# A change to a kernel

A Trainium2 kernel in Tile. Each change is traced through the code before it is run; then its result is given, and at the end why.

## The inputs

From the reference program:

~~~python
D_MODEL = 1024
BATCH = 1
SEQ = 512
DEPTH = 1
HEAD_DIM = 64
MIX_WIDTH = D_MODEL
N_HEADS_A = (MIX_WIDTH // 2) // HEAD_DIM
N_HEADS_B = (MIX_WIDTH // 2) // HEAD_DIM
D_NOPE = HEAD_DIM
D_ROPE = HEAD_DIM // 2
KV_RANK = 2 * HEAD_DIM
V_DIM = HEAD_DIM
IDX_HEADS = 8
IDX_DIM = HEAD_DIM
TOPK_MAX = 256
Q_BLOCK = 128
DILATED_PATTERNS = ((128, 1), (512, 4), (2048, 16))
CROSS_HEADS = 4
CROSS_HEAD_DIM = D_MODEL // CROSS_HEADS
MEM_TOKENS = 256
D_FF = 4 * D_MODEL
ROPE_THETA = 10000.0
NORM_EPS = 1e-6
IN_SIZES = (N_HEADS_A * D_NOPE,
            N_HEADS_A * D_ROPE,
            KV_RANK,
            D_ROPE,
            IDX_HEADS * IDX_DIM,
            IDX_DIM,
            IDX_HEADS,
            3 * N_HEADS_B * HEAD_DIM)
IN_COLS = 512 + 256 + 128 + 32 + 512 + 64 + 8 + 1536 if D_MODEL == 1024 else int(np.sum(IN_SIZES))
DEPTH_2 = 2
GRID_W = 64
CTX_LEN = 256
MIX_WIDTH_2 = D_MODEL
S5_WIDTH = (3 * MIX_WIDTH_2) // 4
S5_H = 16
S5_P = 64
CONV_K = 3
def setup_inputs(seed=0):
    out = dict(first_inputs(seed))
    for name, value in second_inputs(seed + 1).items():
        if name != "x":
            out[name + "_2"] = value
    return out
def setup_inputs(seed=0):
    import zlib
    import numpy as np
    out = dict(_drawn_inputs(seed))
    spreads = {}
    factors = {'norm_mix_g': 3.369,
     'kv_norm_g': 8.0,
     'norm_cross_g': 8.0,
     'norm_mem_g': 8.0,
     'norm_mlp_g': 3.66,
     'norm_final_g': 3.396,
     'ctx_2': 64.0,
     'c_ctx_2': 64.0,
     'norm_g_2': 8.0,
     'ada_b_2': 3.788,
     's5_lam_re_2': 64.0,
     's5_lam_im_2': 38.976,
     's5_log_step_2': 55.712,
     's5_b_re_2': 48.64,
     's5_b_im_2': 45.264,
     's5_c_re_2': 51.76,
     's5_c_im_2': 54.728,
     's5_d_2': 7.582,
     's5_glu_w_2': 2.945,
     's5_glu_b_2': 42.579,
     'pool_scale_2': 40.98,
     'final_g_2': 7.983}
    for name, (base, spread) in spreads.items():
        noise = np.random.default_rng([zlib.crc32(name.encode()), seed]).standard_normal(out[name].shape)
        drawn = base * np.exp(spread * noise) if base else spread * noise
        out[name] = __import__('jax').numpy.asarray(drawn.astype(out[name].dtype))
    for name, factor in factors.items():
        out[name] = (out[name] * factor).astype(out[name].dtype)
    return out
~~~

## The kernel

This version passes the check below. Parts that the changes do not touch are left out, as marked.

~~~python
import math
from itertools import chain
import numpy as np
import concourse.bass as bass
import concourse.tile as tile
from concourse import bacc, mybir
from concourse._compat import with_exitstack
from concourse.bass_utils import run_bass_kernel_spmd
from concourse.masks import make_identity
F32 = mybir.dt.float32
F32R = mybir.dt.float32r
AF = mybir.ActivationFunctionType
OP = mybir.AluOpType
AX = mybir.AxisListType
PSUM = bass.MemoryType.PSUM
S = 512
D = 1024
NB = S // 128
NEG = -1e30
TAKEN = -3e38
def shape_constants():
    f = np.float32
    c = {}
    def rope_tables(d):
        inv = np.power(f(10000.0), -np.arange(0, d, 2, dtype=f) / f(d)).astype(f)
        ang = (np.arange(S, dtype=f)[:, None] * inv[None, :]).astype(f)
        cos, sin = np.cos(ang), np.sin(ang)
        return np.concatenate([cos, cos], 1), np.concatenate([-sin, sin], 1)
    c64, s64 = rope_tables(64)
    c32, s32 = rope_tables(32)
    c["k_rope"] = np.ascontiguousarray(np.concatenate([c64, s64, c32, s32], 1).astype(f))
    p = np.arange(128)[:, None]
    j = np.arange(512)[None, :]
    rel = p + 384 - j
    mult = ((rel >= 0) & (rel <= 128)).astype(np.int64)
    mult += (rel >= 0) & (rel % 4 == 0)
    mult += (rel >= 0) & (rel % 16 == 0)
    with np.errstate(divide="ignore"):
        dm = np.where(mult > 0, 8.0 * np.log(np.maximum(mult, 1)), NEG)
    cm = np.where(rel >= 0, 0.0, NEG)
    c["k_masks"] = np.ascontiguousarray(np.concatenate([dm, cm], 1).astype(f))
    rr, cc = np.divmod(np.arange(S), 64)
    omega = np.power(f(10000.0), -np.arange(256, dtype=f) / f(256)).astype(f)
    ra = (rr.astype(f)[:, None] * omega).astype(f)
    ca = (cc.astype(f)[:, None] * omega).astype(f)
    c["k_pos"] = np.concatenate([np.sin(ra), np.cos(ra), np.sin(ca), np.cos(ca)], 1).astype(f)
    t = np.arange(S).reshape(64, 8).T.ravel()
    w = 2 * np.pi * (np.outer(t, np.arange(S // 2).reshape(32, 8).T.ravel()) % S) / S
    half = np.stack([np.cos(np.pi * t), 0 * t], 1)
    c["k_dft"] = np.concatenate([np.cos(w), half, np.sin(w)], 1).astype(f)
    j = np.arange(64)
    w = 2 * np.pi * (np.outer(j, j) % 64) / 64
    norm = 1.0 / math.sqrt(S * 64)
    eye2 = np.eye(2)
    c["k_chan"] = np.concatenate([np.kron(eye2, np.cos(w)) * norm, -np.kron(eye2, np.sin(w)) * norm], 1).astype(f)
    pool = np.zeros((4, NB, 128, 144))
    for g, win in enumerate((2, 4, 8, 16)):
        m = np.zeros((S, S))
        for q in range(S):
            lo, hi = max(q - win // 2, 0), min(q + win // 2, S)
            m[lo:hi, q] = 1.0 / (hi - lo)
            m[q, q] -= 1.0
        wide = np.zeros((S, S + 16))
        wide[:, 8:-8] = m
        for i in range(NB):
            pool[g, i] = wide[i * 128:(i + 1) * 128, i * 128:i * 128 + 144]
    c["k_pool"] = np.ascontiguousarray(pool.transpose(2, 1, 0, 3).reshape(128, -1).astype(f))
    return c
class Net:
    def __init__(self, ctx, tc, A):
        self.ctx, self.tc, self.nc, self.A = ctx, tc, tc.nc, A
        self.n = 0
    def nm(self, s):
        self.n += 1
        return f"{s}_{self.n}"
    def setup(self):
        ctx, tc, nc, A = self.ctx, self.tc, self.nc, self.A
        P = lambda name, bufs, **k: ctx.enter_context(tc.tile_pool(name=name, bufs=bufs, **k))
        self.const = P("const", 1)
        self.sm = P("sm", 8)
        self.wp = P("wp", 2)
        self.t4 = P("t4", 12)
        self.big = P("big", 9)
        self.ps = P("ps", 1, space=PSUM)
        self.dram = P("dram", 1, space=bass.MemoryType.DRAM)
        self.ident = self.const.tile([128, 128], F32, name="ident")
        make_identity(nc, self.ident)
        self.mhalf = self.const.tile([128, 1], F32, name="mhalf")
        nc.vector.memset(self.mhalf, -0.5)
        self.sides = []
        self.late = []
    def t4k(self, name):
        return self.t4.tile([128, D], F32, tag="t4", name=self.nm(name))
    def b8(self, name, shape, dtype=F32, pool=None):
        return (pool or self.big).tile(list(shape), dtype, tag="b8", name=self.nm(name))
    def wload(self, src, nk, cols, tile=None, parts=1):
        nc = self.nc
        if not isinstance(cols[0], tuple):
            cols = [cols]
        n = sum(b - a for a, b in cols)
        raw = self.wp.tile([128, nk, n], F32, tag="raw", name=self.nm("raw"))
        tile = tile or (lambda what, *a: self.wp.tile(*a, tag=what, name=self.nm(what)))
        hi = tile("whi", [128, nk, n], F32R)
        lo = tile("wlo", [128, nk, n], F32R)
        for j in range(parts):
            u = slice(j * nk // parts, (j + 1) * nk // parts)
            o = 0
            for a, b in cols:
                nc.sync.dma_start(raw[:, u, o:o + b - a],
                                  src[u.start * 128:u.stop * 128, a:b].rearrange("(k p) n -> p k n", p=128))
                o += b - a
            m = max(1024 // n, 1)
            for k in range(u.start, u.stop, m):
                k = slice(k, min(k + m, u.stop))
                nc.scalar.activation(hi[:, k], raw[:, k], AF.Copy)
                nc.vector.tensor_sub(lo[:, k], raw[:, k], hi[:, k].bitcast(F32))
        return hi, lo
    def bank(self, tag, bufs):
        return self.ps.tile([128, 512], F32, tag=tag, bufs=bufs, name=self.nm(tag))
    def mm(self):
        return self.bank("mm", 3)
    def trp(self):
        return self.bank("tr", 2)
    def behind(self, n=200):
        return self.tc.high_priority(offset=-n)
    def step(self):
        for side in self.sides:
            next(side, None)
    def after(self, n, f):
        self.late.append((n, f))
    def flush(self, all=False):
        late, self.late = self.late, []
        for n, f in late:
            if n == 1 or all:
                f()
            else:
                self.late.append((n - 1, f))
    def mm3(self, out, ks, first=True, final=True):
        nc = self.nc
        n = len(ks)
        for i, ((lh, ll), (rh, rl)) in enumerate(ks):
            nc.tensor.matmul(out, lh, rh, start=(first and i == 0), stop=False)
            nc.tensor.matmul(out, lh, rl, start=False, stop=False)
            nc.tensor.matmul(out, ll, rh, start=False, stop=(final and i == n - 1))
    def gemm_tok(self, hT, W, cols, evac, blocks=range(NB), last=1, then=None, ready=(), hold=False):
        nk = len(hT)
        nums = list(range(len(cols)))
        groups = [[n] for n in nums[:len(cols) - last]] + [nums[len(cols) - last:]]
        for g in groups:
            ws = [ready[n] if n < len(ready) else self.wload(W, nk, cols[n]) for n in g]
            self.step()
            for i in blocks:
                for n, w in zip(g, ws):
                    c = cols[n]
                    self.tok(hT, w, i, c[0] if not isinstance(c[0], tuple) else c[0][0], evac)
                if then and g is groups[-1]:
                    then(i)
        if then and not hold:
            self.flush(True)
    def tok(self, hT, w, i, c, evac):
        wh, wl = w
        n = wh.shape[2]
        p = self.mm()[:, :n]
        t = slice(i * 128, i * 128 + 128)
        self.mm3(p, [((h[:, t], l[:, t]), (wh[:, k], wl[:, k])) for k, (h, l) in enumerate(hT)])
        self.flush()
        evac(i, c, n, p)
    def gemm_ch(self, hT, W, cols, evac, first=0, ready=()):
        nk = len(hT)
        nt = hT[0][0].shape[1]
        nums = list(range(len(cols)))
        groups = ([(nums[:first], 2)] if first else []) + [([n], 1) for n in nums[first:]]
        for g, parts in groups:
            ws = [ready[n] if n < len(ready) else self.wload(W, nk, cols[n]) for n in g]
            self.step()
            for q in range(parts):
                t = slice(q * nt // parts, (q + 1) * nt // parts)
                for n, (wh, wl) in zip(g, ws):
                    for m in range(wh.shape[2] // 128):
                        p = self.mm()[:, :nt // parts]
                        u = slice(m * 128, m * 128 + 128)
                        self.mm3(p, [((wh[:, k, u], wl[:, k, u]), (h[:, t], l[:, t])) for k, (h, l) in enumerate(hT)])
                        self.flush()
                        evac(cols[n][0] + m * 128, t, p)
    def gemm_wide(self, hT, W, cols, evac, blocks=range(NB), then=None, ready=(), hold=False):
        nk = len(hT)
        half = nk // 2
        ks = [range(half), range(half, nk)]
        loads = iter(ready)
        load = lambda c, q: next(loads, None) or self.wload(W[q * half * 128:(q + 1) * half * 128], half, c)
        def part(p, i, q, w):
            t = slice(i * 128, i * 128 + 128)
            self.mm3(p, [((hT[k][0][:, t], hT[k][1][:, t]), (w[0][:, k - ks[q][0]], w[1][:, k - ks[q][0]])) for k in ks[q]],
                     q == 0, q == 1)
            self.flush()
        for c in cols:
            n = c[1] - c[0]
            if then and c is cols[-1]:
                ws = [load(c, q) for q in range(2)]
                self.step()
                for i in blocks:
                    p = self.mm()[:, :n]
                    for q in range(2):
                        part(p, i, q, ws[q])
                    evac(i, c[0], n, p)
                    then(i)
                continue
            ps = {}
            for q in range(2):
                w = load(c, q)
                self.step()
                for i in blocks:
# ... lines 213 to 215 left out
                    if q == 1:
                        evac(i, c[0], n, ps[i])
        if then and not hold:
            self.flush(True)
    def row(self, ap, dst, queue=None):
        (queue or self.nc.gpsimd).dma_start(dst, bass.AP(tensor=ap.tensor, offset=ap.offset, ap=[[0, 128], [1, dst.shape[1]]]))
        return dst
    def rms(self, x, n, junk, eps=1e-6):
        nc = self.nc
        ss = self.sm.tile([128, 1], F32, tag="ss", name=self.nm("ss"))
        nc.scalar.activation(junk, x, AF.Square, scale=1.0 / math.sqrt(n), accum_out=ss)
        r = self.sm.tile([128, 1], F32, tag="rinv", name=self.nm("rinv"))
        nc.gpsimd.tensor_scalar(r, ss, eps, 1.0, op0=OP.add, op1=OP.mult)
        nc.gpsimd.tensor_tensor(r, r, self.mhalf, op=OP.pow)
        return r
    def new_T(self, what, nk=8, nt=S, pool=None):
        per = 2048 // nt
        g = [(self.b8(what + "h", (128, per, nt), F32R, pool), self.b8(what + "l", (128, per, nt), F32R, pool))
             for _ in range(nk // per)]
        return g, [(h[:, k], l[:, k]) for h, l in g for k in range(per)]
    def to_T(self, h, parts, i, perm=False):
        nc = self.nc
        t = slice(i * 128, i * 128 + 128)
        per = parts[0][0].shape[1]
        nk = per * len(parts)
        for k0 in range(0, nk, 4):
            p = self.trp().rearrange("p (k t) -> p k t", t=128)
            for k in range(4):
                nc.tensor.transpose(p[:, k], h[:, (k0 + k) * 128:(k0 + k + 1) * 128], self.ident)
            hi, lo = parts[k0 // per]
            k = k0 % per
            if perm:
                f = lambda a: a[:, k:k + 4].rearrange("p a (k c) -> p a c k", k=8)[:, :, i * 16:i * 16 + 16]
                self.split(p.rearrange("p a (c k) -> p a c k", k=8), f(hi), f(lo))
            else:
                self.split(p, hi[:, k:k + 4, t], lo[:, k:k + 4, t])
    def split(self, src, hi, lo):
        self.nc.scalar.activation(hi, src, AF.Copy)
        self.nc.vector.tensor_sub(lo, src, hi.bitcast(F32))
    def norm_T(self, x, g, hT, i, shift=None, perm=False, wait=0):
        nc = self.nc
        h = self.t4k("h")
        r = self.rms(x, D, h)
        nc.vector.scalar_tensor_tensor(h, x, r, g, op0=OP.mult, op1=OP.mult)
        if shift is not None:
            nc.vector.tensor_add(h, h, shift)
        self.after(wait + 1, lambda: self.to_T(h, hT, i, perm))
        if not wait:
            self.flush()
    def gain_row(self, ap):
        return self.row(ap, self.t4k("gain"))
    def rope(self, src, dst, cos, sin, nh, d):
        nc = self.nc
        hd = d // 2
        n = nh * d
        t = self.t4k("rope")
        a = t[:, :n].rearrange("p (h d) -> p h d", d=d)
        b = t[:, 512:512 + n].rearrange("p (h d) -> p h d", d=d)
        nc.vector.tensor_mul(a, src, cos[:, None, :].to_broadcast([128, nh, d]))
        nc.vector.tensor_mul(b[:, :, :hd], src[:, :, hd:], sin[:, None, :hd].to_broadcast([128, nh, hd]))
        nc.vector.tensor_mul(b[:, :, hd:], src[:, :, :hd], sin[:, None, hd:].to_broadcast([128, nh, hd]))
        nc.vector.tensor_add(dst, a, b)
    def load_x(self, i):
        t = self.t4k("x")
        self.nc.sync.dma_start(t, self.A["x"][0, i * 128:(i + 1) * 128, :])
        return t
    def tr(self, srcs, dst, vec=False):
        nc = self.nc
        p = self.trp().rearrange("p (k t) -> p k t", t=128)[:, :len(srcs)]
        m = srcs[0].shape[1]
        for k, s in enumerate(srcs):
            nc.tensor.transpose(p[:m, k], s, self.ident)
        if vec:
            nc.vector.tensor_copy(dst, p[:m])
        else:
            nc.scalar.activation(dst, p[:m], AF.Copy)
    def proj(self):
        nc, A = self.nc, self.A
        W = A["w_in"][0]
        R3 = lambda p, d: p.rearrange("p (h d) -> p h d", d=d)
        ts = [slice(i * 128, i * 128 + 128) for i in range(NB)]
        x = [self.load_x(i) for i in range(0, 1)]
        g = self.row(A["norm_mix_g"][0], self.t4k("gain"), nc.sync)
        x += [self.load_x(i) for i in range(1, 4)]
        hp, hT = self.new_T("hT")
        for i in range(NB):
            self.norm_T(x[i], g, hp, i)
        latent = [((768, 928), (1440, 1512))]
        ws = [self.wload(W, 8, latent[0], parts=4)]
        tab = self.t4k("tab")
        rt = tab[:, :NB * 192].rearrange("p (i n) -> p i n", i=NB)
# ... lines 307 to 325 left out
        self.wi = [None] + [self.sm.tile([128, 8], F32, name=f"wi{i}", bufs=1) for i in range(1, NB)]
        def sbuf(p, n):
            t = self.t4k("pe")
            nc.scalar.activation(t[:, :n], p, AF.Copy)
            return t[:, :n]
# ... lines 331 to 342 left out
            def late():
                pp = self.trp()
                nc.tensor.transpose(pp[:, :128], ckv, self.ident)
                nc.tensor.transpose(pp[:32, 128:256], kr, self.ident)
                nc.tensor.transpose(pp[:, 256:384], t[:, 256:384], self.ident)
                nc.scalar.activation(ckvT[:, ts[i]], pp[:, :128], AF.Copy)
                self.split(pp[:, 256:384], kih[:, ts[i]], kil[:, ts[i]])
                for k in self.kaT:
                    nc.vector.tensor_copy(k[64:96, :, ts[i]], pp[:32, None, 128:256].to_broadcast([32, 4, 128]))
# ... lines 352 to 359 left out
            def late():
                pp = self.trp()[:, :256].rearrange("p (k t) -> p k t", t=128)
                for k in range(2):
                    nc.tensor.transpose(pp[:, k], t[:, k * 128:(k + 1) * 128], self.ident)
                for b in range(2):
                    u, v = slice(64 * b, 64 * b + 64), slice(64 - 64 * b, 128 - 64 * b)
                    hi, lo = [qi[i][w, h + b:h + 4:2] for w in (u, v)]
                    self.split(pp[u], hi, lo)
            self.after(1, late)
        self.gemm_tok(hT, W, latent, e_lat, ready=ws)
        self.gemm_tok(hT, W, cols(928, 1440, 256), e_idx, blocks=range(1, NB))
# ... lines 371 to 381 left out
        def e_b(dst, base):
            def f(i, c, n, p):
                h0 = (c - base) // 64
                t = self.t4k("qkb")[:, :256]
                self.rope(R3(sbuf(p, n), 64), R3(t, 64), c64[i], s64[i], 4, 64)
                self.step()
                self.after(1, lambda: self.tr([t[:, :128], t[:, 128:]], dst[:, h0 // 2:h0 // 2 + 2, ts[i]], vec=bool(i % 2)))
            return f
        def e_v(i, c, n, p):
            c -= 2536
            nc.scalar.activation(self.vb[:, i, c:c + n], p, AF.Copy)
            self.step()
# ... lines 394 to 400 left out
        for _ in self.sides[0]:
# ... lines 402 to 415 left out
            def late():
                pp = self.trp().rearrange("p (k t) -> p k t", t=128)
                for k in range(2):
                    nc.tensor.transpose(pp[:, k], t[:, k * 128:(k + 1) * 128], self.ident)
                for k in range(2):
                    for q in range(4):
                        dst, src = self.qaT[k][64:96, q, ts[i]], pp[q * 32:q * 32 + 32, k]
                        if q % 2:
                            nc.vector.tensor_copy(dst, src)
                        else:
                            nc.scalar.activation(dst, src, AF.Copy)
            self.after(1, late)
        def e_qn(c, t, p):
            q, h = self.qaT[c // 256], c // 64 % 4
            nc.scalar.activation(q[:64, h], p[:64], AF.Copy)
            nc.vector.tensor_copy(q[:64, h + 1], p[64:])
# ... lines 432 to 436 left out
    def index(self, i, qi, acc):
# ... lines 438 to 450 left out
        for j in range(16):
            m8 = self.sm.tile([128, 8], F32, tag="m8", name=self.nm("m8"))
# ... lines 453 to 458 left out
    def soft(self, p, mask, scale, w):
        nc = self.nc
        t = self.t4k("soft")
        s, e = t[:, :w], t[:, 512:512 + w]
        st = self.sm.tile([128, 4], F32, tag="st", name=self.nm("st"))
        nc.vector.tensor_tensor_reduce(s, p, mask, scale=-scale, scalar=3e38, op0=OP.add, op1=OP.min,
                                       accum_out=st[:, 0:1])
        nc.scalar.activation(e, s, AF.Exp, bias=st[:, 0:1], scale=-1.0, accum_out=st[:, 1:2])
        nc.vector.reciprocal(st[:, 2:3], st[:, 1:2])
        nc.vector.tensor_scalar(e, e, st[:, 2:3], None, op0=OP.mult)
        return e
    def attend(self, i, kind):
# ... lines 471 to 488 left out
        def turn(es):
            pt = self.t4k("pt")
            for b, e in enumerate(es):
                pp = self.trp()
                for j in range(i + 1):
                    nc.tensor.transpose(pp[:, j * 128:(j + 1) * 128], e[:, j * 128:(j + 1) * 128], self.ident)
                dst = pt[:, b * 512:b * 512 + w]
                if b:
                    nc.vector.tensor_copy(dst, pp[:, :w])
                else:
                    nc.scalar.activation(dst, pp[:, :w], AF.Copy)
            return pt
        def values(hp, pt):
            if hp == 0:
                o.append(self.bank("pv", 1).rearrange("p (h t) -> p h t", t=128))
            v = self.va if kind else self.vb
            for j in range(i + 1):
                for b in range(2):
                    h = 2 * hp + b
                    nc.tensor.matmul(o[0][64 * b:64 * b + 64, hp], v[:, j, h * 64:h * 64 + 64],
                                     pt[:, b * 512 + j * 128:b * 512 + j * 128 + 128], start=(j == 0), stop=(j == i))
            if hp == 3:
                hi, lo = (self.oa if kind else self.ob)[0][0]
                self.split(o[0], hi[:, :, ts], lo[:, :, ts])
        for hp in range(4):
# ... lines 514 to 516 left out
            def late(hp=hp, es=es):
                pt = turn(es)
                self.after(1, lambda: values(hp, pt))
            self.after(1, late)
    def add_to_x(self, i, c, n, p):
        self.nc.vector.tensor_add(self.x[i][:, c:c + n], p, self.x[i][:, c:c + n])
    def mem_norm(self):
        nc, A = self.nc, self.A
        g = self.gain_row(A["norm_mem_g"][0])
        mp, self.mT = self.new_T("mT", nt=256)
        for i in range(2):
            x = self.t4k("mem")
            nc.sync.dma_start(x, A["mem"][0, i * 128:(i + 1) * 128, :])
            self.norm_T(x, g, mp, i, wait=3 + i)
    def mem_path(self):
        nc, A = self.nc, self.A
        self.kcT = [self.b8("kcT", (128, 8, 256), F32R, self.big2) for _ in range(2)]
        self.vc = self.b8("vc", (128, 2, 1024), pool=self.big2)
        W = A["w_kv_cross"][0]
        self.gemm_ch(self.mT, W, cols(0, D, 256), lambda c, t, p: self.split(p, *[k[:, c // 128] for k in self.kcT]))
        self.gemm_wide(self.mT, W, cols(D, 2 * D, 512),
                       lambda i, c, n, p: nc.scalar.activation(self.vc[:, i, c - D:c - D + n], p, AF.Copy),
                       blocks=range(2))
    def cross(self):
        nc, A = self.nc, self.A
        g = self.gain_row(A["norm_cross_g"][0])
        hp, hT = self.new_T("hc")
        self.gemm_tok(self.oa[1], A["w_out"][0][:512], cols(0, D, 512), self.add_to_x, last=2,
                      then=lambda i: self.norm_T(self.x[i], g, hp, i, wait=2))
        self.mem_path()
        qp, qT = self.new_T("qc")
        def e_q(c, t, p):
            hi, lo = qp[c // 512]
            k = c // 128 % 4
            self.split(p, hi[:, k], lo[:, k])
# ... lines 552 to 557 left out
        def weights(i, h):
            ts = slice(i * 128, i * 128 + 128)
            p = self.bank("sc", 2)[:, :256]
            self.mm3(p, [([t[:, ts] for t in qT[2 * h + k]], [t[:, 2 * h + k] for t in self.kcT]) for k in range(2)])
            return self.soft(p, zero, 1.0 / 16, 256)
        def turn(e):
            pp = self.trp()
            for j in range(2):
                nc.tensor.transpose(pp[:, j * 128:(j + 1) * 128], e[:, j * 128:(j + 1) * 128], self.ident)
            pt = self.t4k("pt")[:, :256]
            nc.scalar.activation(pt, pp[:, :256], AF.Copy)
            return pt
        def values(i, h, pt):
            ts = slice(i * 128, i * 128 + 128)
            if h % 2 == 0:
                o[0] = self.bank("pv", 1).rearrange("p (k t) -> p k t", t=128)
            for k in range(2):
                for j in range(2):
                    c = h * 256 + k * 128
                    nc.tensor.matmul(o[0][:, 2 * (h % 2) + k], self.vc[:, j, c:c + 128], pt[:, j * 128:(j + 1) * 128],
                                     start=(j == 0), stop=(j == 1))
            if h % 2:
                hi, lo = op[h // 2]
                self.split(o[0], hi[:, :, ts], lo[:, :, ts])
# ... lines 582 to 597 left out
        self.gemm_wide(oT, A["w_o_cross"][0], cols(0, D, 512), self.add_to_x,
                       then=lambda i: self.norm_T(self.x[i], g, hp, i, wait=2))
    def mlp(self):
        nc, A = self.nc, self.A
        hT = self.hm
# ... lines 603 to 612 left out
            def e_up(c, t, p):
                k = c // 128 % 4
                w = t.stop - t.start
                b = self.t4k("r")
                r, s = b[:, :w], b[:, 512:512 + w]
                nc.scalar.activation(r, p, AF.Relu)
                nc.scalar.activation(s, r, AF.Square)
                self.split(s, ap[0][:, k, t], ap[1][:, k, t])
# ... lines 621 to 623 left out
        for _ in self.sides.pop():
            pass
        return aT
    def first(self):
        A = self.A
        self.proj()
        self.x = [self.load_x(i) for i in range(NB)]
        self.vectors()
        self.sides = [self.ada()]
        self.mem_norm()
        self.gemm_tok(self.ob[1], A["w_out"][0][512:], cols(0, D, 512), self.add_to_x)
        self.cross()
    def ada(self):
        nc, A = self.nc, self.A
# ... lines 638 to 640 left out
        cond = self.const.tile([128, 2, 8], F32, name="cond")
        ones = self.const.tile([128, 32], F32, name="ones")
# ... lines 643 to 646 left out
        self.adaD = self.dram.tile([2, 6144], F32, name="adaD")
        for g in range(6):
# ... lines 649 to 652 left out
            bt, gt = bg[:, :512], bg[:, 512:]
            rows = lambda t, v: t[64 * v:64 * v + 64].rearrange("(q r) n -> q r n", r=32)[:, 0]
            for v in vs:
                nc.gpsimd.dma_start(rows(bt, v), A["ada_b_2"][layer, part * D:part * D + D].rearrange("(q n) -> q n", q=2))
# ... lines 657 to 659 left out
            for k in range(8):
# ... lines 661 to 668 left out
                if k < 6:
                    yield
            yield
            def late(g=g, part=part, vs=vs, acc=acc, bt=bt, gt=gt):
                n = 64 * len(vs)
                p = self.bank("sc", 2)
                for v in vs:
                    for q in range(2):
                        u = slice(64 * v + 32 * q, 64 * v + 32 * q + 32)
                        nc.tensor.matmul(p[u], ones, acc[v][:, q * 512:q * 512 + 512], start=True, stop=True,
                                         tile_position=(0, u.start))
                nc.vector.tensor_add(bt[:n], p[:n], bt[:n])
# ... lines 681 to 685 left out
    def ada_rows(self, v, layer):
        o = layer * 3072
        return self.row(self.adaD[v, o + D:o + 2 * D], self.t4k("G")), self.row(self.adaD[v, o:o + D], self.t4k("shift"))
    def chunk_major(self, p, UC, m0, n):
        nc = self.nc
        for m in range(128 // n):
            dst = UC[:n, :, m0 + m]
            src = p[m * n:(m + 1) * n].rearrange("p (g h) -> p g h", h=16)
            if m % 2:
                nc.vector.tensor_copy(dst, src)
            else:
                nc.scalar.activation(dst, src, AF.Copy)
    def ctx_norm(self):
        nc, A = self.nc, self.A
        G, shift = self.ada_rows(1, 0)
        hp, self.cT = self.new_T("cx", nt=256)
        for i in range(2):
            x = self.t4k("ctx")
            nc.sync.dma_start(x, A["ctx_2"][0, i * 128:(i + 1) * 128, :])
            self.norm_T(x, G, hp, i, shift, perm=True)
    def s5_inputs(self, hT, w, u, ctx):
        nc = self.nc
        n, nb = (32, 2) if ctx else (64, NB)
        UC = self.b8("UC", (128, 16, 8, 16))
        for i in range(nb):
            self.tok(hT, w, i, 0, lambda i, c, _, p: self.chunk_major(p, UC, 8 // nb * i, n))
        ng = 512 // n
        for g0 in range(0, 16, ng):
            pt = self.trp().rearrange("p (g c) -> p g c", c=n)
            for g in range(ng):
                nc.tensor.transpose(pt[:, g], UC[:n, g0 + g].rearrange("p k h -> p (k h)"), self.ident[:n, :n])
            if ctx:
                nc.scalar.activation(u[:, :, 0:32], pt, AF.Copy)
                nc.vector.tensor_copy(u[:, :, 96:128], pt)
            elif g0:
                nc.vector.tensor_copy(u[:, g0:g0 + ng, 32:96], pt)
            else:
                nc.scalar.activation(u[:, g0:g0 + ng, 32:96], pt, AF.Copy)
    def exp(self, x, scr, minus1):
        nc = self.nc
        V = nc.vector
        n, r, q, f = scr
        xc = f
        V.tensor_scalar(xc, x, -88.0, 88.0, op0=OP.max, op1=OP.min)
        V.tensor_scalar(n, xc, 1.0 / math.log(2.0), 12582912.0, op0=OP.mult, op1=OP.add)
        V.tensor_scalar(n, n, -12582912.0, None, op0=OP.add)
        V.scalar_tensor_tensor(r, n, -0.693359375, xc, op0=OP.mult, op1=OP.add)
        V.scalar_tensor_tensor(r, n, 2.12194440e-4, r, op0=OP.mult, op1=OP.add)
        V.tensor_scalar(q, r, 1.0 / 5040, None, op0=OP.mult)
        for c in (720, 120, 24, 6, 2, 1):
            V.scalar_tensor_tensor(q, q, 1.0 / c, r, op0=OP.add, op1=OP.mult)
        V.tensor_scalar(n, n, 127.0, 8388608.0, op0=OP.add, op1=OP.mult)
        i = r.bitcast(mybir.dt.int32)
        V.tensor_copy(i, n)
        two = i.bitcast(F32)
        V.tensor_mul(q, q, two)
        V.scalar_tensor_tensor(q, two, -1.0 if minus1 else 0.0, q, op0=OP.add, op1=OP.add)
        return q
    def s5_load(self):
        nc, A = self.nc, self.A
        self.bb = bb = self.pp.tile([128, 2, 784], F32, tag="bb", bufs=1, name="bb")
        self.cp = cp = self.pp.tile([128, 2, 768], F32, tag="cp", bufs=1, name="cp")
        nc.vector.memset(bb[:, :, 768:], 0.0)
        for r, ap in enumerate((A["s5_b_re_2"], A["s5_b_im_2"])):
            yield
            for g in range(2):
                for q in range(6):
# ... lines 753 to 755 left out
        for r, ap in enumerate((A["s5_c_re_2"], A["s5_c_im_2"])):
            yield
            for q0 in (0, 3):
                t = self.ptile("c")
# ... lines 760 to 764 left out
                for q in range(3):
                    nc.tensor.transpose(p[:, q * 128:(q + 1) * 128], t[:, q * 128:(q + 1) * 128], self.ident)
                nc.scalar.activation(cp[:, r, q0 * 128:q0 * 128 + 384], p, AF.Copy, scale=(-1.0 if r else 1.0))
        self.ds = ds = self.pp.tile([128, 12], F32, tag="ds", bufs=1, name="ds")
# ... lines 769 to 775 left out
    def s5_tables(self):
        nc, A = self.nc, self.A
        V = nc.vector
        N = 48
# ... lines 780 to 791 left out
        R = lambda t: t.rearrange("p (g q) -> p g q", g=2)
# ... lines 793 to 829 left out
        pw = self.pp.tile([128, 864], F32, tag="pw", bufs=1, name="pw")[:, :864].rearrange("p (r e n) -> p r e n", r=2, e=9)
        kap = self.pp.tile([128, 2, 48], F32, tag="kap", bufs=1, name="kap")
# ... lines 832 to 846 left out
        self.s5A = self.const.tile([128, 2, 2, 24], F32, name="s5A")
        self.s5B = self.const.tile([128, 2, 2, 24], F32, name="s5B")
# ... lines 849 to 869 left out
    def s5_matrices(self, pw, kap):
        nc, A = self.nc, self.A
        V = nc.vector
        self.WinD = self.dram.tile([128, 24, 2, 2, 128], F32, name="WinD")
        self.ED = self.dram.tile([128, 24, 2, 2, 128], F32, name="ED")
        self.WD = self.dram.tile([48, 16, 240], F32, name="WD")
# ... lines 876 to 889 left out
        z0 = self.pp.tile([128, 12, 16], F32, tag="z0", bufs=1, name="z0")
# ... lines 891 to 912 left out
        for d in (1, 0):
            for o in range(3):
                q = 3 * d + o
                for l0 in (0, 4):
# ... lines 917 to 934 left out
                    for m in range(2):
                        for r in range(2):
                            for s in range(4):
                                g = s % 2
                                l = 2 * m + s // 2
                                u = slice(64 * g, 64 * g + 64)
                                n0 = (q * 8 + l0 + l) * 16
                                nc.tensor.matmul(p[32 * s:32 * s + 32, m], bb[u, r, n0:n0 + 32],
                                                 e4[r][u, l, 1 - k0:9 - k0].rearrange("p k h -> p (k h)"),
                                                 start=(r == 0), stop=(r == 1), tile_position=(64 * g, 32 * s))
                    st = pp("lag")[:, :256].rearrange("p (l n) -> p l n", l=2)
                    nc.scalar.activation(st, p, AF.Copy)
                    zl = slice(o * 4 + l0 // 2, o * 4 + l0 // 2 + 2)
                    if d:
                        V.tensor_add(z0[:, zl], p[:, :, 112:], z0[:, zl])
# ... lines 950 to 956 left out
    def vectors(self):
        nc, A = self.nc, self.A
        t = self.t4k("vecs")[:32, :128]
        nc.gpsimd.dma_start(t[0:12], A["conv_w_2"][0].rearrange("k (a p) -> (k a) p", p=128))
        nc.gpsimd.dma_start(t[12:16], A["pool_scale_2"].rearrange("o (a p) -> (o a) p", p=128))
        nc.gpsimd.dma_start(t[16:22], A["s5_glu_b_2"].rearrange("o (a p) -> (o a) p", p=128))
        p = self.trp()
        nc.tensor.transpose(p[:, :22], t[:22], self.ident[:22, :22])
        v = self.const.tile([128, 22], F32, name="vecs")
        nc.vector.tensor_copy(v, p[:, :22])
        self.conv_w, self.pool_s, self.glu_b = v[:, 0:12], v[:, 12:16], v[:, 16:22]
    def prep(self):
        with self.tc.tile_pool(name="pp", bufs=7) as self.pp:
            yield from self.s5_load()
            tables = yield from self.s5_tables()
            yield
            yield
            yield from self.s5_matrices(*tables)
    def ptile(self, name):
        return self.pp.tile([128, 576], F32, tag="pp", name=self.nm(name))
    def nat(self, src, hi, lo):
        f = lambda a: a.rearrange("p (c k) -> p k c", k=8)
        return src.rearrange("p (k c) -> p k c", k=8), f(hi), f(lo)
    def gated(self, gate):
        nc = self.nc
        def f(i, c, n, p):
            t = self.t4k("gt")[:, :n]
            nc.vector.tensor_mul(t, p, gate[:, c:c + n])
            nc.vector.tensor_add(self.x[i][:, c:c + n], t, self.x[i][:, c:c + n])
        return f
    def even_in(self, aT, ws):
        nc, A = self.nc, self.A
        V = nc.vector
        W = A["even_w_in_2"][0]
        gf, G, shift = self.rows
        hp, hT = self.new_T("hl")
        def latent(i):
            x = self.x[i]
            r = self.rms(x, D, self.t4k("junk"))
            pos = self.t4k("pos")
            nc.sync.dma_start(pos, A["k_pos"][i * 128:(i + 1) * 128])
            V.scalar_tensor_tensor(x, x, r, gf, op0=OP.mult, op1=OP.mult)
            V.tensor_add(x, x, pos)
            self.norm_T(x, G, hp, i, shift, perm=True, wait=5)
        self.gemm_tok(aT, A["w_down"][0][7 * 512:], cols(0, D, 512), self.add_to_x, last=2, then=latent, hold=True)
        U = [self.b8("U", (128, 16, 128)) for _ in range(3)]
        ws = ws + [self.wload(W, 8, (512, 768))]
        for ctx, h in ((True, self.cT), (False, hT)):
            for w, u in zip(ws, U):
                self.s5_inputs(h, w, u, ctx)
            self.flush(True)
        return hT, U
    def even(self, hT, U, vpool):
        nc, A = self.nc, self.A
        V = nc.vector
        W = A["even_w_in_2"][0]
        St = vpool.tile([128, 96, 2, 2, 24], F32, name="St")
        fl = St.rearrange("p s d r g -> p (s d r g)")
        def steps(d, j0, dj, n, g0, gn, swap):
            a = ((95 - j0) * 96 + 48 if d else j0 * 96) + g0
            ap = [list(fl.ap[0]), [-96 * dj if d else 96 * dj, n], [-24 if swap else 24, 2], [1, gn]]
            return bass.AP(tensor=fl.tensor, offset=fl.offset + a + (24 if swap else 0), ap=ap)
        def tree(g0, gn):
            mt = [self.t4k("tree"), self.t4k("tree")]
            for lev in range(5):
                h = 1 << lev
                n = 16 // h
                for d in range(2):
                    m1, m2 = mt[d][:, :4 * n * gn].rearrange("p (k m r g) -> k p m r g", k=2, m=n, r=2)
                    to = lambda t: t.to_broadcast([128, n, 2, gn])
                    if lev:
                        P3 = self.s5P[:, lev - 1, :, d * 24 + g0:d * 24 + g0 + gn]
                        a, b = to(P3[:, None, 0:1]), to(P3[:, None, 1:3])
                    else:
                        a, b = [to(t[:, None, d, :, g0:g0 + gn]) for t in (self.s5A, self.s5B)]
                    dst = steps(d, 2 * h - 1, 2 * h, n, g0, gn, False)
                    V.tensor_mul(m1, a, steps(d, h - 1, 2 * h, n, g0, gn, False))
                    V.tensor_mul(m2, b, steps(d, h - 1, 2 * h, n, g0, gn, True))
                    V.tensor_add(m1, m1, dst)
                    V.tensor_add(dst, m1, m2)
        for gp in range(24):
# ... lines 1038 to 1042 left out
            for d in range(2):
                for r in range(2):
                    for g in range(2):
                        u = 64 * (g ^ gp % 2)
                        nc.tensor.matmul(p[u:u + 64, 2 * d + r], win[:, gp % 2, d, r, 64 * g:64 * g + 64],
                                         U[o][:, 8 * g + l, 32 * d:32 * d + 96], start=True, stop=True)
            dst = St[:, :, :, :, gp].rearrange("p s d r -> p (d r) s")
            if gp % 2 and gp < 16:
# ... lines 1051 to 1054 left out
        tree(16, 8)
        def at(d, j, swap=False):
            a = (95 - j) * 96 + 48 if d else j * 96
            ap = [list(fl.ap[0]), [-24, 2] if swap else [24, 2], [1, 24]]
            return bass.AP(tensor=fl.tensor, offset=fl.offset + a + (24 if swap else 0), ap=ap)
        mt = self.const.tile([128, 192], F32, name="scan").rearrange("p (d m r g) -> d m p r g", d=2, m=2, r=2)
        with self.behind(3000):
            for j in range(32, 96):
                for d in range(2):
                    V.tensor_mul(mt[d][0], self.s5A[:, d], at(d, j - 1))
                for d in range(2):
                    V.tensor_mul(mt[d][1], self.s5B[:, d], at(d, j - 1, swap=True))
                for d in range(2):
                    V.tensor_add(mt[d][0], mt[d][0], at(d, j))
# ... lines 1069 to 1071 left out
        def e_z(c, ts, p):
            k = (c - D) // 128
            nc.scalar.activation(sz[k // 4][:, k % 4], p, AF.Silu)
        ub = [self.t4.tile([128, NB, 256], F32R, tag="t4", name=self.nm("ub")) for _ in range(2)]
        def e_ub(i, c, n, p):
            t = self.t4k("ubf")[:, :n]
            nc.scalar.activation(t, p, AF.Copy)
            self.split(t, ub[0][:, i], ub[1][:, i])
# ... lines 1080 to 1083 left out
        for o in range(3):
            T = self.b8("T", (128, 16, 128))
# ... lines 1086 to 1090 left out
        yf = [self.t4.tile([128, 2, 512], F32R, tag="t4", name=self.nm("yf")) for _ in range(2)]
# ... lines 1092 to 1148 left out
        for o in range(3):
            YC = YCs[o]
            for l0 in (0, 4):
                ps = [b[:, :256].rearrange("p (l n) -> p l n", l=2) for b in (self.bank("sc", 2), self.mm())]
                E = self.b8("E", (128, 4, 2, 2, 128))
# ... lines 1154 to 1169 left out
            def late(g_o=ga[o], YC=YC):
                for k0 in (0, 4):
                    p = self.trp()
                    for k in range(4):
                        nc.tensor.transpose(p[:, k * 128:(k + 1) * 128], YC[:, k0 + k].rearrange("p l h -> p (l h)"), self.ident)
                    nc.scalar.activation(g_o.rearrange("p (g k c) -> p k g c", g=2, k=8)[:, k0:k0 + 4],
                                         p.rearrange("p (k g c) -> p k g c", k=4, g=2), AF.Gelu_apprx_tanh)
# ... lines 1177 to 1180 left out
        gh2, gl2 = [self.t4.tile([128, 2, 512], F32R, tag="t4", name=self.nm("ga")) for _ in range(2)]
        for o, (hi, lo) in enumerate(((gh[:, 0:2], gl[:, 0:2]), (gh[:, 2:4], gl[:, 2:4]), (gh2, gl2))):
# ... lines 1183 to 1188 left out
        def e_glu(c, ts, p):
            k = c // 128
            t = self.t4k("sg")[:, :512]
            nc.scalar.activation(t, p, AF.Sigmoid, bias=self.glu_b[:, k:k + 1])
            V.tensor_mul(t, t, sz[k // 4][:, k % 4])
            hi, lo = yp[k // 4]
            self.split(*self.nat(t, hi[:, k % 4], lo[:, k % 4]))
        self.gemm_ch(gT, A["s5_glu_w_2"][0], cols(0, 768, 256), e_glu)
        return yT[:6], gate
    def odd(self, ye, gate, big3):
        nc, A = self.nc, self.A
        V = nc.vector
        W = A["odd_w_in_2"][0]
        ws = [self.wload(W[:512], 4, (0, 512), tile=lambda *a: self.b8(*a, pool=big3))]
        G, shift = self.ada_rows(0, 1)
        hp, hT = self.new_T("h2")
        self.gemm_wide(ye, A["even_w_out_2"][0][:768], cols(0, D, 512), self.gated(gate),
                       then=lambda i: self.norm_T(self.x[i], G, hp, i, shift, wait=2))
        u = self.b8("pu", (128, NB, 512), pool=big3)
        def e_u(i, c, n, p):
            nc.scalar.activation(u[:, i, c:c + n], p, AF.Copy)
        self.gemm_wide(hT, W, [(0, 512)], e_u, ready=ws)
        sz = [self.b8("sz", (128, 4, 512), pool=big3 if k else None) for k in range(2)]
        def e_z(c, ts, p):
            k = (c - 2048) // 128
            nc.scalar.activation(sz[k // 4][:, k % 4], p, AF.Silu)
# ... lines 1215 to 1231 left out
            def late(g=g, t=t):
                p = self.mm()
                nc.tensor.matmul(p, pw[:, g], t[:, :512], start=True, stop=True)
                V.scalar_tensor_tensor(t[:, 512:], p, self.pool_s[:, g:g + 1], sz[0][:, g], op0=OP.mult, op1=OP.mult)
                self.split(t[:, 512:], yp[0][0][:, g], yp[0][1][:, g])
# ... lines 1237 to 1239 left out
        def e_c(c, ts, p):
            nc.scalar.activation(cg[:, c // 128 - 4], p, AF.Copy)
        def e_x(c, ts, p):
            k = c // 128 - 8
            t = self.t4k("conv")
            o = cv[:, k]
            V.memset(t[:, 0:1], 0.0)
            V.memset(t[:, 513:514], 0.0)
            V.tensor_mul(t[:, 1:513], p, cg[:, k])
            w = lambda j: self.conv_w[:, 4 * j + k:4 * j + k + 1]
            nc.scalar.activation(o, t[:, 1:513], AF.Copy, scale=w(1))
            V.scalar_tensor_tensor(o, t[:, 0:512], w(0), o, op0=OP.mult, op1=OP.add)
            V.scalar_tensor_tensor(o, t[:, 2:514], w(2), o, op0=OP.mult, op1=OP.add)
            V.tensor_mul(o, o, sz[1][:, k])
        def e_b(c, ts, p):
            k = c // 128 - 12
            t = self.t4k("yd")[:, :512]
            V.tensor_mul(t, p, cv[:, k])
            self.split(t, yp2[0][0][:, k], yp2[0][1][:, k])
        self.gemm_ch(hT, W, cols(512, 1024, 256), e_c)
        self.gemm_ch(hT, W, cols(1024, 1536, 256), e_x)
        self.gemm_ch(hT, W, cols(1536, 2048, 256), e_b)
        gate = self.row(self.adaD[0, 3072 + 2 * D:3072 + 3 * D], self.t4k("gate"))
        g = self.gain_row(A["final_g_2"])
        self.gemm_wide(yT + yT2, A["odd_w_out_2"][0], cols(0, D, 512), self.gated(gate), then=lambda i: self.finish(i, g))
    def finish(self, i, g):
        nc = self.nc
        x = self.x[i]
        t = self.t4k("out")
        ss = self.sm.tile([128, 3], F32, tag="sf", bufs=4, name=self.nm("sf"))
        for k, u in enumerate((slice(0, 512), slice(512, D))):
            nc.scalar.activation(t[:, u], x[:, u], AF.Square, scale=1.0 / math.sqrt(D), accum_out=ss[:, k:k + 1])
        r = ss[:, 2:3]
        nc.vector.scalar_tensor_tensor(r, ss[:, 0:1], 1e-6, ss[:, 1:2], op0=OP.add, op1=OP.add)
        nc.gpsimd.tensor_tensor(r, r, self.mhalf, op=OP.pow)
        for u in (slice(0, 512), slice(512, D)):
            nc.vector.scalar_tensor_tensor(t[:, u], x[:, u], r, g[:, u], op0=OP.mult, op1=OP.mult)
            nc.sync.dma_start(self.A["out"][0, i * 128:(i + 1) * 128, u], t[:, u])
    def run(self):
        tc = self.tc
        self.setup()
        with tc.tile_pool(name="big2", bufs=4) as self.big2:
            self.first()
        aT = self.mlp()
        with tc.tile_pool(name="wx", bufs=2) as wx:
            held = lambda what, *a: wx.tile(*a, tag=what, name=self.nm(what))
            ws = [self.wload(self.A["even_w_in_2"][0], 8, c, held) for c in cols(0, 512, 256)]
            S = self.even_in(aT, ws)
        with tc.tile_pool(name="st", bufs=1) as vpool:
            ye = self.even(*S, vpool)
        with tc.tile_pool(name="big3", bufs=4) as big3:
            self.odd(*ye, big3)
def cols(a, b, n):
    return [(c, min(c + n, b)) for c in range(a, b, n)]
NAMES = ("x mem norm_mix_g w_in kv_norm_g w_uk w_uv w_out norm_cross_g norm_mem_g w_q_cross w_kv_cross w_o_cross "
         "norm_mlp_g w_up w_down norm_final_g c_2 ctx_2 c_ctx_2 norm_g_2 ada_w_2 ada_b_2 even_w_in_2 even_w_out_2 "
         "s5_lam_re_2 s5_lam_im_2 s5_log_step_2 s5_b_re_2 s5_b_im_2 s5_c_re_2 s5_c_im_2 s5_d_2 s5_glu_w_2 s5_glu_b_2 "
         "fnet_w_2 odd_w_in_2 odd_w_out_2 pool_w_2 pool_scale_2 conv_w_2 final_g_2").split()
@with_exitstack
def tile_kernel(ctx, tc, A):
    Net(ctx, tc, A).run()
def kernel(**inputs):
    arrays = {n: np.asarray(inputs[n]) for n in NAMES}
    arrays.update(shape_constants())
    nc = bacc.Bacc("TRN2", target_bir_lowering=False, num_devices=1)
    A = {n: nc.dram_tensor(n + "_dram", list(a.shape), mybir.dt.from_np(a.dtype), kind="ExternalInput").ap()
         for n, a in arrays.items()}
    A["out"] = nc.dram_tensor("out_0_dram", [1, S, D], F32, kind="ExternalOutput").ap()
    with tile.TileContext(nc) as tc:
        tile_kernel(tc, A)
    r = run_bass_kernel_spmd(nc, [{n + "_dram": a for n, a in arrays.items()}], core_ids=[0])
    return r.results[0]["out_0_dram"]
~~~

## The check

Each version is built for the chip and then run in the instruction-level simulator with its race detector on. The run must end, and the outputs must be finite and agree with the reference within bounds. A version can fail by a data race, a semaphore race, a deadlock, NaN or inf, wrong values, a read of memory that it has not written, or a refusal by the build. The simulator fills memory that was never written with NaN and refuses most reads of bytes that still belong to an earlier tile. Tile gives a tile its slot at its first write; tiles of one tag take their slots in the order in which the code first writes them, while other ready work may be reordered; a deadlock over slots is found when the kernel is built. The race detector takes semaphore waits and drains, with what follows from them, as order. Queue order serves between TensorE's matmuls and transposes, except in the row-tile case below; on another engine it does not order a compute instruction's write after an earlier compute instruction's read, whatever the distance. It also counts as data races, when nothing orders them, two engines on one PSUM bank and 32-partition quadrant, reads included; two matmuls from different row tiles of one tiling mode into one bank and quadrant; and two Pool instructions in which different Q7 cores both read or both write the same 16 partitions, the cores being counted from each operand's start partition. A wait on an engine's compute instruction covers its earlier compute instructions. Most reads of SBUF or PSUM bytes last written under another tensor's name are refused, padding included.

## Change 1, to the kernel above

~~~diff
--- before.py
+++ after.py
@@ -85,6 +85,8 @@
         self.dram = P("dram", 1, space=bass.MemoryType.DRAM)
         self.ident = self.const.tile([128, 128], F32, name="ident")
         make_identity(nc, self.ident)
+        self.order = self.const.tile([128, 128], F32, name="order")
+        nc.vector.tensor_copy(self.order.rearrange("p (k c) -> p c k", k=8), self.ident.rearrange("p (c k) -> p c k", k=8))
         self.mhalf = self.const.tile([128, 1], F32, name="mhalf")
         nc.vector.memset(self.mhalf, -0.5)
         self.sides = []
@@ -241,12 +243,16 @@
         for k0 in range(0, nk, 4):
             p = self.trp().rearrange("p (k t) -> p k t", t=128)
             for k in range(4):
-                nc.tensor.transpose(p[:, k], h[:, (k0 + k) * 128:(k0 + k + 1) * 128], self.ident)
+                u = slice((k0 + k) * 128, (k0 + k + 1) * 128)
+                if perm:
+                    nc.tensor.matmul(p[:, k], h[:, u], self.order, start=True, stop=True)
+                else:
+                    nc.tensor.transpose(p[:, k], h[:, u], self.ident)
             hi, lo = parts[k0 // per]
             k = k0 % per
             if perm:
-                f = lambda a: a[:, k:k + 4].rearrange("p a (k c) -> p a c k", k=8)[:, :, i * 16:i * 16 + 16]
-                self.split(p.rearrange("p a (c k) -> p a c k", k=8), f(hi), f(lo))
+                f = lambda a: a[:, k:k + 4].rearrange("p a (k c) -> p a k c", k=8)[:, :, :, i * 16:i * 16 + 16]
+                self.split(p.rearrange("p a (k c) -> p a k c", k=8), f(hi), f(lo))
             else:
                 self.split(p, hi[:, k:k + 4, t], lo[:, k:k + 4, t])
     def split(self, src, hi, lo):
@@ -709,6 +715,8 @@
         UC = self.b8("UC", (128, 16, 8, 16))
         for i in range(nb):
             self.tok(hT, w, i, 0, lambda i, c, _, p: self.chunk_major(p, UC, 8 // nb * i, n))
+            if i < nb - 1:
+                yield
         ng = 512 // n
         for g0 in range(0, 16, ng):
             pt = self.trp().rearrange("p (g c) -> p g c", c=n)
@@ -721,6 +729,7 @@
                 nc.vector.tensor_copy(u[:, g0:g0 + ng, 32:96], pt)
             else:
                 nc.scalar.activation(u[:, g0:g0 + ng, 32:96], pt, AF.Copy)
+        yield
     def exp(self, x, scr, minus1):
         nc = self.nc
         V = nc.vector
@@ -998,12 +1007,18 @@
             V.scalar_tensor_tensor(x, x, r, gf, op0=OP.mult, op1=OP.mult)
             V.tensor_add(x, x, pos)
             self.norm_T(x, G, hp, i, shift, perm=True, wait=5)
-        self.gemm_tok(aT, A["w_down"][0][7 * 512:], cols(0, D, 512), self.add_to_x, last=2, then=latent, hold=True)
         U = [self.b8("U", (128, 16, 128)) for _ in range(3)]
+        first = self.s5_inputs(self.cT, ws[0], U[0], True)
+        def block(i):
+            latent(i)
+            if i in (1, 2):
+                next(first)
+        self.gemm_tok(aT, A["w_down"][0][7 * 512:], cols(0, D, 512), self.add_to_x, last=2, then=block, hold=True)
         ws = ws + [self.wload(W, 8, (512, 768))]
-        for ctx, h in ((True, self.cT), (False, hT)):
-            for w, u in zip(ws, U):
-                self.s5_inputs(h, w, u, ctx)
+        for h, ctx in ((self.cT, True), (hT, False)):
+            for w, u in list(zip(ws, U))[1 if ctx else 0:]:
+                for _ in self.s5_inputs(h, w, u, ctx):
+                    pass
             self.flush(True)
         return hT, U
     def even(self, hT, U, vpool):
@@ -1301,7 +1316,7 @@
 def kernel(**inputs):
     arrays = {n: np.asarray(inputs[n]) for n in NAMES}
     arrays.update(shape_constants())
-    nc = bacc.Bacc("TRN2", target_bir_lowering=False, num_devices=1)
+    nc = bacc.Bacc("TRN2", target_bir_lowering=False, num_devices=1, dynamic_dma_scratch_size=8192)
     A = {n: nc.dram_tensor(n + "_dram", list(a.shape), mybir.dt.from_np(a.dtype), kind="ExternalInput").ap()
          for n, a in arrays.items()}
     A["out"] = nc.dram_tensor("out_0_dram", [1, S, D], F32, kind="ExternalOutput").ap()
~~~

### Trace

1. The hunks, in order.
   - `setup` adds const tile `order`, [128,128] F32, 512 B per partition, filled by a VectorE copy from `ident`.
   - `to_T` with `perm` uses a matmul against `order` instead of a transpose. Its `split` view is now `p a k c`. It touches the "tr" banks and the `parts` tiles.
   - `s5_inputs` becomes a generator with `yield` after each block but the last, and one at the end.
   - `even_in` creates `U` earlier, runs the context input of `ws[0]` inside the `w_down` gemm through `block`, and drains the remaining generators afterwards.
   - `kernel` passes `dynamic_dma_scratch_size=8192`.

2. `order` contents. The destination view `"p (k c) -> p c k", k=8` and source view `"p (c k) -> p c k", k=8` are both [128,16,8]. Element (c,k) gives `order[p, 16k+c] = ident[p, 8c+k]`. All 128 columns are covered: (0,0)→0, (7,3)→55, (15,7)→127. The reader in `to_T` names this same tile, and the GpSimd-to-VectorE and VectorE-to-TensorE dependencies go through tracked tiles. No column is left as NaN.

3. The permuting matmul. The output is `h[:, u].T @ order`, so `p[ch, 16k+c] = h[8c+k, ch]`. Formerly `p[ch, 8c+k]` held that value and the view transposed it. Now source `"p a (k c) -> p a k c"` has shape [128,4,8,16]. The destination for nt=512 is [128,4,8,64] cut to `i*16:i*16+16`. Token 8c+k of block i lands at 64k+16i+c, as before. For context, nt=256, it lands at 32k+16i+c, also as before. The string's `k` does not collide with the Python `k` set by `k = k0 % per`.

4. Legality and bits. Both operands are SBUF F32 on 128 partitions, and the output is 128 fp32 columns of one bank. Four `start=True, stop=True` matmuls share the bank. Does one `first_mm` spoil another's group? The Trainium skill's page "PSUM — Partial Sum Buffer" says it clears bits, not data, and each group here is a single overwriting matmul over its own columns. The data of the earlier three stay. All four use the full row tile, so TensorE queue order serves. One-hot products add only zeros to one value, since every row of `h` is finite and written.

5. Generator trips for `first`, with ctx True, n=32, nb=2. The first `next`, at block 1, creates `UC`, runs `tok` for block 0, and stops at `yield` because 0 < 1. The second `next`, at block 2, runs `tok` for block 1, skips the inner yield, makes 16 transposes with ng=16, writes `U[0][:, :, 0:32]` and `[..., 96:128]`, and stops at the last `yield`. Nothing useful follows that yield, so abandoning the generator loses no write. `8 // nb * i` gives m0 = 0 and 4. With four slices each, all eight k positions of `UC[:32]` are written before the transposes read them.

6. The remaining loops. `[1 if ctx else 0:]` parses as a conditional lower bound. Context handles weights 1 and 2; the main stream handles 0, 1 and 2. Each generator is exhausted by `for _ in`. `ws[0]` was bound before `ws` is rebuilt with three entries, and it sits in pool `wx`, which is open throughout. Columns 0:32, 32:96 and 96:128 of all three `U` tiles are written.

7. Deferred callbacks: could the extra `flush` inside `first` run a `to_T` at a wrong time or miss one? `wait=5` queues count 6. L0 is queued at block 0. Block 1's two toks make it 4; L1 is queued, and `first`'s tok makes L0=3, L1=5. Block 2's two toks make L0=1, L1=3; L2 is queued. The tok in `first` fires L0 and leaves L1=2, L2=5. Block 3's second tok fires L1 and leaves L2=3; L3 is queued. The context toks for weights 1 and 2 leave L2=2, then 1, then fire L2. L3 ends at 2 and `self.flush(True)` fires it. Every block of `hT` is written before the False pass begins. `to_T` itself never calls `flush`, so the nesting is harmless.

8. Slots of "b8", nine bufs. The printed `a*` pair of the last MLP chunk takes 2 (its allocation is partly left out), and `cT` with nt=256 takes 2. Block 1 adds `UC`: 5. L0 in block 2 first writes `hl`, four tiles: 9. Then `U[0]` wants a tenth slot while `aT` is still needed by block 3. Is this a cycle? `UC`'s last readers are the 16 transposes, and they precede `nc.scalar.activation(u[:, :, 0:32], pt, AF.Copy)`, which depends on them anyway. `UC` is released, and `U[0]` takes that slot without waiting for block 3. The margin is zero, but it holds.

9. Later slots. After block 3, `aT` gives back two. Held: `cT` 2, `hl` 4, `U[0]` 1, making 7. `UC` for weight 1 and `U[1]` fit. `UC` for weight 2 reuses the earlier one: 9, and `U[2]` takes either `cT`, after its last tok, or the transposed `UC`. In the main pass `UC` uses a `cT` slot. The earlier `hm` tiles feed only the up projection, whose end precedes these matmuls on TensorE; lines of `mlp` are left out, so no further holder can be counted.

10. Slots of "t4", twelve. Four `x` tiles and three rows make 7. At block 2: h0, h1, junk, pos and h2 bring the tiles seen in the printed lines to 12. Formerly L0 fired only in block 3, so h0's life is now shorter. At block 3, L1 has fired before `latent(3)`, leaving h2 plus three new ones. `first` itself takes no t4 tile.

11. PSUM. `first` uses "mm" for tok and "tr" for `to_T` and the transposes. With L0 fired inside tok, the `mm` bank waits for `chunk_major`, which does not need "tr"; the two `to_T` banks are emptied by `split`. There is no circular wait, and writers and readers of each bank are tied through the tile's dependencies.

12. `cT` is now read earlier. Its creation call is in left-out lines, but the old `even_in` contains no call to `ctx_norm`. Printed `self.sides.pop()` drains a side before `mlp` returns. Whether another side remains is not visible.

13. Space. `order` adds 512 B, while the scratch parameter drops from the 16 KiB reserve to 8 KiB, so room grows by about 7.5 KiB. Is 8 KiB enough for descriptors? The debugging page names too many Pool descriptors for the carveout as a hang cause. The printed Pool loads, `row` and `vectors`, have contiguous runs: 128 rows over 16 engines are some 9 descriptors per side, about 144 B each. Pool loads in the left-out s5 and ada lines cannot be counted.

14. Weighing. Permutation, callback counts and coverage all agree. The riskiest new access is the first write to `U[0]` at full "b8" occupancy with `aT` still live; the `UC` transposes just ahead of that write close it. What stays open is the smaller descriptor scratch and the unseen holders. The forecast is a pass.

Verdict before the run: it passes the check (chance of passing: 80 in 100).

### Result

The version passed the check. It also gave the right result on a Trainium2 chip.

## Why change 1 passed

A near version read memory that it had not written, or went out of bounds:

~~~text
RuntimeError: Attempt to read data for sbuf tensor hlh_1453_8448 (id: 977) accessed memory that's potentially conflicting with
  - hmh_924_4759 (line 97, id: 597)
~~~

From that version to this one:

~~~diff
--- before.py
+++ after.py
@@ -1009,16 +1009,16 @@
             self.norm_T(x, G, hp, i, shift, perm=True, wait=5)
         U = [self.b8("U", (128, 16, 128)) for _ in range(3)]
-        ctx = chain(*[self.s5_inputs(self.cT, w, u, True) for w, u in zip(ws, U)])
+        first = self.s5_inputs(self.cT, ws[0], U[0], True)
         def block(i):
             latent(i)
-            next(ctx)
+            if i in (1, 2):
+                next(first)
         self.gemm_tok(aT, A["w_down"][0][7 * 512:], cols(0, D, 512), self.add_to_x, last=2, then=block, hold=True)
         ws = ws + [self.wload(W, 8, (512, 768))]
-        for _ in self.s5_inputs(self.cT, ws[2], U[2], True):
-            pass
-        parts = [self.s5_inputs(hT, w, u, False) for w, u in zip(ws, U)]
-        for n in (0, 0, 0, 1, 1, 1, 0, 1, 2, 2, 2, 2):
-            next(parts[n])
-        self.flush(True)
+        for h, ctx in ((self.cT, True), (hT, False)):
+            for w, u in list(zip(ws, U))[1 if ctx else 0:]:
+                for _ in self.s5_inputs(h, w, u, ctx):
+                    pass
+            self.flush(True)
         return hT, U
     def even(self, hT, U, vpool):
~~~

The fragile point is when `hT` is first read. `to_T` with `perm=True` sends token 8c+k of block i to column 64k+16i+c. Columns 0:128, which `tok` reads for block 0, therefore hold 16-column strips from all four latent blocks, among them 48:64 and 112:128 from block 3. No main-stream `tok` may be issued until every deferred `to_T` has run.

`latent` queues them with `wait=5`, six flushes each. Here the block 3 callback has 2 flushes left after the last context `tok`. The `self.flush(True)` that closes the context pass fires it before any `s5_inputs(hT, w, u, False)`.

The near version had no such line between `ws[2]`'s context input and `next(parts[0])`. By the printed counts, block 3's callback had 3 left there. `tok` emits its matmuls before `self.flush()`, so main blocks 0, 1 and 2 were emitted before that `to_T`. They read strips of `hlh` that nothing had written, in a slot whose bytes still belonged to `hmh`. The message names both tiles; that the reader is the block 0 matmul is likely. The rule, from the check and the message, is that most reads of an earlier tile's bytes are refused.

The kernel before the change had the same flush after its context pass.

The trace in hindsight. The forecast was right. Step 7 decided it: its counts recompute correctly, and it names `self.flush(True)` as what fires L3 before the main pass. With step 3's column 64k+16i+c this is the real protection. Step 14 instead ranks the first write to `U[0]` as riskiest; the near run points to the `hT` reads.

Step 13 is false in "The printed Pool loads, `row` and `vectors`": `ada` also prints `nc.gpsimd.dma_start(rows(bt, v), ...)`, two rows of 512 floats.

The pass settles for this program the doubts left in steps 8 and 9 (slots, unseen `mlp` holders), 12 (when `cT` is written) and 13 (scratch size); the separate chip run also gave the right result with 8192. Steps 8, 9, 12 and 13 rested partly on left-out lines.

To carry over. When deferred transposes write a permuted layout and the consumers are interleaved or moved, map one consumer block's columns back to their producer blocks, and count flushes to show that every one of those callbacks is emitted before the first read.
